# A change to a kernel

A Trainium2 kernel in Tile for eight cores. Each change is traced through the code before it is run; then its result is given, and at the end why.

## The inputs

From the reference program:

~~~python
D_MODEL = 2048
BATCH = 1
SEQ = 512
DEPTH = 1
N_MIXERS = 3
PLE_DIM = 256
D_FF = 4 * D_MODEL
CHUNK = 64
EPS = 1e-6
GLA_HEADS = 4
GLA_DK = D_MODEL // 2 // GLA_HEADS
GLA_DV = D_MODEL // GLA_HEADS
GLA_GATE_RANK = 16
GLA_GATE_NORM = 16.0
HGRN_EXPAND = 128
HGRN_HEADS = D_MODEL // HGRN_EXPAND
HGRN_DK = HGRN_EXPAND
HGRN_DV = D_MODEL // HGRN_HEADS
SSM_EXPAND = 2
SSM_DINNER = SSM_EXPAND * D_MODEL
SSM_HEADDIM = 64
SSM_HEADS = SSM_DINNER // SSM_HEADDIM
SSM_GROUPS = 8
SSM_STATE = 128
SSM_CONV = 4
SSM_CONV_DIM = SSM_DINNER + 2 * SSM_GROUPS * SSM_STATE
N_GLA = len(range(0, DEPTH, N_MIXERS))
N_HGRN = len(range(1, DEPTH, N_MIXERS))
N_SSM = len(range(2, DEPTH, N_MIXERS))
kernel_name = 'hybrid_gla_hgrn2_mamba2_trunk'
~~~

The reference program's inputs, by name, type and shape, before any split over the cores:

~~~text
x: bfloat16 [1, 512, 2048]
p: bfloat16 [1, 1, 512, 256]
norm_mix: bfloat16 [1, 2048]
norm_mlp: bfloat16 [1, 2048]
norm_ple: bfloat16 [1, 2048]
norm_final: bfloat16 [2048]
w_up: bfloat16 [1, 2048, 8192]
w_down: bfloat16 [1, 8192, 2048]
w_ple_proj: bfloat16 [1, 256, 2048]
w_ple_gate: bfloat16 [1, 2048, 2048]
gla_w_in: bfloat16 [1, 2048, 6160]
gla_w_gk2: bfloat16 [1, 16, 1024]
gla_b_gk: bfloat16 [1, 1024]
gla_gn: bfloat16 [1, 512]
gla_w_out: bfloat16 [1, 2048, 2048]
hgrn_lb_logits: bfloat16 [1, 2048]
hgrn_w_in: bfloat16 [0, 2048, 8192]
hgrn_gn: bfloat16 [0, 128]
hgrn_w_out: bfloat16 [0, 2048, 2048]
ssm_w_in: bfloat16 [0, 2048, 10304]
ssm_conv_w: bfloat16 [0, 4, 6144]
ssm_conv_b: bfloat16 [0, 6144]
ssm_dt_bias: bfloat16 [0, 64]
ssm_a_log: bfloat16 [0, 64]
ssm_d: bfloat16 [0, 64]
ssm_norm: bfloat16 [0, 4096]
ssm_w_out: bfloat16 [0, 4096, 2048]
~~~

## The kernel

This version passes the check below. Parts that the changes do not touch are left out, as marked.

~~~python
import ml_dtypes
import numpy as np
from concourse import bass, mybir
from concourse.replica_groups import get_cc_xor_peer_info
BF = mybir.dt.bfloat16
F32 = mybir.dt.float32
I32 = mybir.dt.int32
U16 = mybir.dt.uint16
AF = mybir.ActivationFunctionType
OP = mybir.AluOpType
AX = mybir.AxisListType
G = [list(range(8))]
EPS = 1e-6
D = 2048
NLV = 8
def input_shard_spec():
    c8 = ("core_a", "core_b", "hbm")
    return {
        "norm_mlp": (None, c8),
        "norm_ple": (None, c8),
        "norm_final": (c8,),
        "w_up": (None, None, c8),
        "w_down": (None, c8, None),
        "w_ple_proj": (None, None, c8),
        "w_ple_gate": (None, None, c8),
        "gla_w_gk2": (None, None, c8),
        "gla_b_gk": (None, c8),
        "gla_gn": (None, "hbm"),
        "gla_w_out": (None, None, c8),
    }
# ... lines 31 to 39 left out
def _run(g):
    for _ in g:
        pass
def _mix(a, b, na, nb):
    da = db = False
    while not (da and db):
        for _ in range(na):
            if not da:
                da = next(a, StopIteration) is StopIteration
        for _ in range(nb):
            if not db:
                db = next(b, StopIteration) is StopIteration
def _take(g, n):
    for _ in range(n):
        next(g, None)
def kernel(tc, ins, outs):
    nc = tc.nc
    V, S, PE, PL, SY = nc.vector, nc.scalar, nc.tensor, nc.gpsimd, nc.sync
    out = outs[0]
    pid = SY.partition_id()
    x_in = ins["x"][0]
    w_in = ins["gla_w_in"][0].rearrange("(k p) n -> p k n", p=128)
    def kview(ap):
        return ap.rearrange("(k p) n -> p k n", p=128)
# ... lines 64 to 68 left out
    with tc.sbuf_pool(name="per", bufs=1) as per, tc.psum_pool(name="ps", bufs=1) as psp:
        def psb():
            return psp.tile([128, 512], F32, name="big", tag="big", bufs=4)
        def pst(dt=BF):
            return psp.tile([128, 1024 if dt == BF else 512], dt, name="tr", tag="tr", bufs=2)
        def pss():
            return psp.tile([128, 512], F32, name="sm", tag="sm", bufs=2)
        def rsqrt_g(pool, ss, n, scale, nm, res, iters=2):
            x = pool.tile([128, n], F32, name="nwx_" + nm, bufs=2)
            y = pool.tile([128, n], F32, name="nwy_" + nm, bufs=2)
            t = pool.tile([128, n], F32, name="nwt_" + nm, bufs=2)
            res.append(y)
            V.tensor_scalar(x[:], ss, scale, EPS, OP.mult, OP.add)
            yield
            V.tensor_scalar(y[:].bitcast(I32), x[:].bitcast(I32), 1, None, OP.logical_shift_right)
            yield
            V.tensor_scalar(y[:].bitcast(I32), y[:].bitcast(I32), -1.0, float(0x5F3759DF), OP.mult, OP.add)
            yield
            for _ in range(iters):
                if n == 1:
                    V.scalar_tensor_tensor(t[:], y[:], x[:], y[:], OP.mult, OP.mult)
                else:
                    V.tensor_tensor(t[:], y[:], y[:], OP.mult)
                    yield
                    V.tensor_tensor(t[:], t[:], x[:], OP.mult)
                yield
                V.tensor_scalar(t[:], t[:], -0.5, 1.5, OP.mult, OP.add)
                yield
                V.tensor_tensor(y[:], y[:], t[:], OP.mult)
                yield
        def wait_for(late, early):
            tc.add_manual_dep(late.ins, early.ins.name, mybir.DependencyInfo(mybir.DependencyClass.Sync, mybir.DependencyReason.DATA),
                              reason="load order")
        wout = per.tile([128, 16, 256], BF, name="wout")
        wup = per.tile([128, 16, 1024], BF, name="wup")
        wple = per.tile([128, 2, 256], BF, name="wple")
        wdnA = per.tile([128, 4, 2048], BF, name="wdnA")
        og_r = per.tile([128, 16, 512], BF, name="og_r")
        hm_r = per.tile([128, 16, 512], BF, name="hm_r")
        at_r = per.tile([128, 1280], BF, name="at_r")
        ss1_r = per.tile([128, 2, 8, 2], F32, name="ss1_r")
        ss2_r = per.tile([128, 2, 8, 2], F32, name="ss2_r")
        ident = per.tile([128, 128], BF, name="ident")
        nv = per.tile([128, 20], F32, name="nv")
        gnh = per.tile([128, 2], F32, name="gnh")
        h1 = per.tile([128, 4, 256], F32, name="h1")
        xo = per.tile([128, 4, 256], BF, name="xo")
        r2 = per.tile([128, 2, 2], F32, name="r2")
        pleh = per.tile([128, 4, 256], F32, name="pleh")
        nfin = per.tile([128, 256], BF, name="nfin")
        nmlp = per.tile([128, 256], BF, name="nmlp")
        nple = per.tile([128, 256], BF, name="nple")
        p1_cm = tc.sbuf_pool(name="p1", bufs=1)
        p1 = p1_cm.__enter__()
        identf = p1.tile([128, 128], F32, name="identf")
        ones_b = p1.tile([128, 128], BF, name="ones_b")
        xT = p1.tile([128, 16, 512], BF, name="xT")
        wv = p1.tile([128, 16, 272], BF, name="wv")
        wq = p1.tile([128, 16, 128], BF, name="wq")
        wk = p1.tile([128, 16, 128], BF, name="wk")
        wog = p1.tile([128, 16, 256], BF, name="wog")
        pin = p1.tile([128, 4, 256], BF, name="pin")
        pT = p1.tile([128, 2, 512], BF, name="pT")
        wgk = p1.tile([16, 128], BF, name="wgk")
        masks = p1.tile([128, 7, 128], BF, name="masks")
        nrows = p1.tile([20, 128], BF, name="nrows")
        ones_f = p1.tile([128, 256], F32, name="ones_f")
        nbgk = p1.tile([128, 1], F32, name="nbgk")
        ssx = p1.tile([128, 4], F32, name="ssx")
        v = p1.tile([128, 4, 256], BF, name="v")
        Rb = p1.tile([128, 512], F32, name="Rb")
        Bc = p1.tile([128, 512], F32, name="Bc")
        kT = p1.tile([128, 512], BF, name="kT")
        qT = p1.tile([128, 512], BF, name="qT")
        og = p1.tile([128, 2, 512], BF, name="og")
        atp = p1.tile([128, 1280], BF, name="atp")
        att = p1.tile([128, 1280], BF, name="att")
        p1a_cm = tc.sbuf_pool(name="p1a", bufs=1)
        p1a = p1a_cm.__enter__()
        xs = p1a.tile([128, 4, 2048], BF, name="xs")
# ... lines 149 to 151 left out
        S.dma_start(out=nrows[0:16, :], in_=ins["norm_mix"][0].rearrange("(k p) -> k p", p=128))
        S.dma_start(out=nrows[16:18, :], in_=ins["gla_gn"][0].rearrange("(k p) -> k p", p=128))
        S.dma_start(out=nrows[18:19, :], in_=ins["gla_b_gk"][:, :])
        S.dma_start(out=nrows[19:20, :], in_=ins["gla_b_gk"][:, :])
        SY.dma_start(out=ident[:], in_=ident_d[:])
        for tb in range(2):
            SY.dma_start(out=xs[:, tb, :], in_=x_in[tb * 128:(tb + 1) * 128, :])
        for j in range(2):
            SY.dma_start(out=wv[:, 8 * j:8 * j + 8, 0:256], in_=w_in[:, 8 * j:8 * j + 8, bass.ds(pid * 256 + 2048, 256)])
            if j == 0:
                SY.dma_start(out=wv[:, :, 256:272], in_=w_in[:, :, 6144:6160])
        SY.dma_start(out=identf[:], in_=identf_d[:])
        SY.dma_start(out=wgk[:], in_=ins["gla_w_gk2"][0])
        for tb in range(2, 4):
            SY.dma_start(out=xs[:, tb, :], in_=x_in[tb * 128:(tb + 1) * 128, :])
        SY.dma_start(out=wk[:], in_=w_in[:, :, bass.ds(pid * 128 + 1024, 128)])
        SY.dma_start(out=wq[:], in_=w_in[:, :, bass.ds(pid * 128, 128)])
        SY.dma_start(out=masks[:].rearrange("p l t -> p (l t)"), in_=masks_d[:])
# ... lines 170 to 185 left out
        wz = p1a.tile([128, 512], BF, name="wz")
        wz2 = p1a.tile([128, 8], BF, name="wz2")
# ... lines 188 to 201 left out
        def hsl(h):
            return slice(256 * h, 256 * h + 256)
        def xt_group(h, g, on_act):
            hs = hsl(h)
            tp = pst()
            for kk in range(4):
                for u in range(2):
                    PE.transpose(tp[:, kk * 256 + u * 128:kk * 256 + u * 128 + 128],
                                 xs[:, 2 * h + u, (4 * g + kk) * 128:(4 * g + kk + 1) * 128], ident[:])
            if on_act:
                for kk in range(4):
                    S.activation(xT[:, 4 * g + kk, hs], tp[:, kk * 256:kk * 256 + 256], AF.Copy, scale=nv[:, 4 * g + kk:4 * g + kk + 1])
            else:
                V.tensor_tensor(xT[:, 4 * g:4 * g + 4, hs], tp[:].rearrange("p (k t) -> p k t", k=4),
                                nv[:, 4 * g:4 * g + 4].unsqueeze(2).to_broadcast([128, 4, 256]), OP.mult)
        def xsq(tb):
            junk = p1a.tile([128, 2048], BF, name="junk", bufs=1)
            S.activation(junk[:], xs[:, tb, :], AF.Square, accum_out=ssx[:, tb:tb + 1])
        def rx_g(h):
            return rsqrt_g(p1, ssx[:, 2 * h:2 * h + 2], 2, 1.0 / D, "x", rx)
        vps = {}
        def v_mm(h):
            hs = hsl(h)
            vps[h] = [psb() for _ in range(2)]
            for k in range(16):
                for u in range(2):
                    PE.matmul(vps[h][u][:, 0:272], xT[:, k, hs][:, u * 128:u * 128 + 128], wv[:, k, :], start=(k == 0), stop=(k == 15))
                yield
        def rb(h):
            rps = pss()
            for u in range(2):
                dg = p1b.tile([128, 128], F32, name="dg", bufs=2)
                V.tensor_scalar(dg[:], identf[:], rx[h][:, u:u + 1], None, OP.mult)
                PE.matmul(rps[:, u * 128:(u + 1) * 128], ones_f[:, 0:128], dg[:], start=True, stop=True)
            V.tensor_copy(Rb[:, hsl(h)], rps[:, 0:256])
        def v_evac(h):
            for u in range(2):
                S.activation(v[:, 2 * h + u, :], vps[h][u][:, 0:256], AF.Copy, scale=rx[h][:, u:u + 1])
        def gk1(h):
            lr = p1b.tile([128, 2, 16], BF, name="lr", bufs=2)
            for u in range(2):
                V.tensor_scalar(lr[:, u, :], vps[h][u][:, 256:272], rx[h][:, u:u + 1], None, OP.mult)
            tp = pss()
            tv = tp[:].bitcast(BF)
            for u in range(2):
                PE.transpose(tv[0:16, u * 128:(u + 1) * 128], lr[:, u, :], ident[:])
            lrT = p1b.tile([16, 256], BF, name="lrT", bufs=2)
            V.tensor_copy(lrT[:], tv[0:16, 0:256])
            return lrT
        def gk2(h, lrT):
            zp = pss()
            PE.matmul(zp[:, 0:256], wgk[:], lrT[:], start=True, stop=True)
            sp = p1b.tile([128, 256], F32, name="sp", bufs=2)
            S.activation(sp[:], zp[:, 0:256], AF.Softplus, bias=nbgk[:], scale=-1.0)
            return sp
        def gk3(h, sp):
            V.tensor_tensor_scan(Bc[:, hsl(h)], ones_f[:], sp[:], 0.0, OP.mult, OP.add)
        def mm_fm(h, w, j, ps, c):
            for k in range(16):
                PE.matmul(ps[:, c:c + 256], w[:, k, j * 128:(j + 1) * 128], xT[:, k, hsl(h)], start=(k == 0), stop=(k == 15))
                yield
        def kq_evac(h, ps, dst, sc):
            V.scalar_tensor_tensor(dst[:, hsl(h)], ps[:, 0:256], sc, Rb[:, hsl(h)], OP.mult, OP.mult)
        def og_evac(h, gp):
            hs = hsl(h)
            gt = p1b.tile([128, 2, 256], F32, name="gt", bufs=1)
            th = p1b.tile([128, 2, 256], F32, name="th", bufs=1)
            V.tensor_tensor(gt[:], gp[:].rearrange("p (j t) -> p j t", j=2), Rb[:, hs].unsqueeze(1).to_broadcast([128, 2, 256]), OP.mult)
            S.activation(th[:], gt[:], AF.Tanh, scale=0.5)
            V.scalar_tensor_tensor(og[:, :, hs], th[:], 1.0, gt[:], OP.add, OP.mult)
        E_ = {}
        def decay(h, g):
            eng = V if g == 0 else PL
            hs = hsl(h)
            dt_ = p1b.tile([128, 4, 256], F32, name="dt_", bufs=2)
            e = p1b.tile([128, 4, 256], BF, name="e", bufs=4)
            for i in range(4):
                L = 2 << (4 * g + i)
                H = L // 2
                n = 256 // L
                Bv = Bc[:, hs].rearrange("p (n l) -> p n l", l=L)
                dv = dt_[:, i, :].rearrange("p (n l) -> p n l", l=L)
                mid = Bv[:, :, H - 1:H].to_broadcast([128, n, H])
                eng.tensor_tensor(dv[:, :, 0:H], Bv[:, :, 0:H], mid, OP.subtract)
                eng.tensor_tensor(dv[:, :, H:L], mid, Bv[:, :, H:L], OP.subtract)
            S.activation(e[:], dt_[:], AF.Exp, scale=1.0 / 16.0)
            for i in range(4):
                E_[h, 4 * g + i + 1] = e[:, i, :]
        def decay9(h):
            hs = hsl(h)
            e9 = p1b.tile([128, 256], BF, name=f"e9{h}")
            if h == 0:
                d9 = p1b.tile([128, 256], F32, name="d9")
                PL.tensor_tensor(d9[:], Bc[:, hs], Bc[:, 255:256].to_broadcast([128, 256]), OP.subtract)
                S.activation(e9[:], d9[:], AF.Exp, scale=1.0 / 16.0)
            else:
                S.activation(e9[:], Bc[:, hs], AF.Exp, scale=-1.0 / 16.0)
            E_[h, 9] = e9
        def att_g(h):
# ... lines 301 to 303 left out
            def scaled(l):
                L = 1 << l
                H = L // 2
                xl = p1b.tile([128, 256], BF, name="xl", bufs=4)
                xv = xl[:].rearrange("p (n l) -> p n l", l=L)
                ev = E_[h, l].rearrange("p (n l) -> p n l", l=L)
                V.tensor_tensor(xv[:, :, 0:H], ev[:, :, 0:H], kT[:, hs].rearrange("p (n l) -> p n l", l=L)[:, :, 0:H], OP.mult)
                V.tensor_tensor(xv[:, :, H:L], ev[:, :, H:L], qT[:, hs].rearrange("p (n l) -> p n l", l=L)[:, :, H:L], OP.mult)
                return xl
# ... lines 313 to 355 left out
            if h == 1:
                x9k = p1b.tile([128, 256], BF, name="x9k")
                x9q = p1b.tile([128, 256], BF, name="x9q")
# ... lines 359 to 365 left out
        def acs(h):
            return slice(0, 384) if h == 0 else slice(384, 1280)
        def send_att(h):
            cs = acs(h)
            for arm in tc.SwitchCoreId([mybir.EngineType.Pool], n=128):
                p = get_cc_xor_peer_info(int(arm.logical), 1)
                cc.remote_dma(at_r[:, cs], atp[:, cs], remote_sem=cc.sems[h], pid=p.peer_pid,
                              routing_id=p.peer_routing_id, dma_engine_mask=p.peer_dma_mask)
                cc.wait_inc(cc.sems[h], bin(p.peer_dma_mask).count("1"), acquire=[at_r[:, cs]])
        def att_sum(h):
            cs = acs(h)
            V.tensor_tensor(att[:, cs], atp[:, cs], at_r[:, cs], OP.add)
        def o_half(h):
            hs = hsl(h)
            c0 = 384 * h
            ob = p1b.tile([128, 2, 256], BF, name="ob", bufs=2)
            sq = p1b.tile([128, 2, 256], BF, name="sq", bufs=2)
            op = psb()
            for j in range(2):
                js = slice(j * 128, (j + 1) * 128)
                for u in range(2):
                    tt = 2 * h + u
                    mm = [(v[:, tt, js], att[:, c0 + u * 128:c0 + u * 128 + 128])]
                    if u == 1:
                        mm.append((v[:, tt - 1, js], att[:, c0 + 256:c0 + 384]))
                    if h == 1:
                        for s in range(2):
                            mm.append((v[:, s, js], att[:, 768 + s * 256 + u * 128:768 + s * 256 + u * 128 + 128]))
                    for i, (a, b_) in enumerate(mm):
                        PE.matmul(op[:, j * 256 + u * 128:j * 256 + (u + 1) * 128], a, b_, start=(i == 0), stop=(i == len(mm) - 1))
            for j in range(2):
                V.scalar_tensor_tensor(ob[:, j, :], op[:, j * 256:(j + 1) * 256], gnh[:, j:j + 1], og[:, j, hs], OP.mult, OP.mult)
            S.activation(sq[:].rearrange("p j t -> p (j t)"), op[:], AF.Square)
            inc = cc.remote_dma_broadcast_einops(
                og_r[:].rearrange("p (r c) t -> p r c t", r=8)[:, :, :, hs], ob[:], remote_sem=cc.sems[2 + h], repeat="R p c t -> S p R c t")
            cc.wait_inc(cc.sems[2 + h], inc, acquire=[og_r[:, :, hs]])
            sp_ = pss()
            for u in range(2):
                for j in range(2):
                    PE.matmul(sp_[:, u:u + 1], sq[:, j, u * 128:(u + 1) * 128], ones_b[:, 0:1], start=(j == 0), stop=(j == 1))
            ssb = p1b.tile([128, 2], F32, name="ssb", bufs=2)
            S.copy(ssb[:], sp_[:, 0:2])
            inc = cc.remote_dma_broadcast_einops(ss1_r[:, h], ssb[:], remote_sem=cc.sems[4 + h], repeat="R p c -> S p R c")
            cc.wait_inc(cc.sems[4 + h], inc, acquire=[ss1_r[:, h]])
        rh = {}
        def rh_g(h):
            sr = per.tile([128, 4, 2], F32, name="sr", bufs=2)
            sv = ss1_r[:, h].rearrange("p (a b) c -> p a b c", b=2)
            V.tensor_tensor(sr[:], sv[:, :, 0, :], sv[:, :, 1, :], OP.add)
            rh[h] = []
            yield from rsqrt_g(per, sr[:].rearrange("p a c -> p (a c)"), 8, 1.0 / 512.0, "h", rh[h])
        hT_ = {}
        def wout_g(h):
            hT = per.tile([128, 2, 256], BF, name="hT", bufs=2)
            ssc = per.tile([128, 2], F32, name="ssc", bufs=2)
            hT_[h] = (hT, ssc)
            tp = pss()
            tpv = tp[:].bitcast(BF)
            def tail(u, tb):
                hb = per.tile([128, 256], BF, name="hb", bufs=2)
                V.tensor_tensor(hb[:], h1[:, tb, :], nmlp[:], OP.mult)
                for c in range(2):
                    PE.transpose(tpv[:, c * 256 + u * 128:c * 256 + u * 128 + 128], hb[:, c * 128:(c + 1) * 128], ident[:])
                jk = per.tile([128, 256], BF, name="jk", bufs=1)
                S.activation(jk[:], h1[:, tb, :], AF.Square, accum_out=ssc[:, u:u + 1])
            for u in range(2):
                tb = 2 * h + u
                for hp in range(2):
                    ps = psb()
                    for w in range(2):
                        hd = 2 * hp + w
                        for k in range(4):
                            PE.matmul(ps[:, w * 256:(w + 1) * 256], og_r[:, 4 * hd + k, tb * 128:(tb + 1) * 128], wout[:, 4 * hd + k, :], start=(k == 0), stop=(k == 3))
                            yield
                    if u == 1 and hp == 0:
                        tail(0, tb - 1)
                    for w in range(2):
                        hd = 2 * hp + w
                        V.scalar_tensor_tensor(h1[:, tb, :], ps[:, w * 256:(w + 1) * 256], rh[h][0][:, 2 * hd + u:2 * hd + u + 1],
                                               xo[:, tb, :] if hd == 0 else h1[:, tb, :], OP.mult, OP.add)
            tail(1, tb)
            V.tensor_copy(hT[:].rearrange("p c t -> p (c t)"), tpv[:, 0:512])
        def send_h1(h):
            hT, ssc = hT_[h]
            hs = hsl(h)
            inc = cc.remote_dma_broadcast_einops(
                hm_r[:].rearrange("p (r c) t -> p r c t", r=8)[:, :, :, hs], hT[:], remote_sem=cc.sems[6 + h], repeat="R p c t -> S p R c t")
            cc.wait_inc(cc.sems[6 + h], inc, acquire=[hm_r[:, :, hs]])
            inc = cc.remote_dma_broadcast_einops(ss2_r[:, h], ssc[:], remote_sem=cc.sems[8 + h], repeat="R p c -> S p R c")
            cc.wait_inc(cc.sems[8 + h], inc, acquire=[ss2_r[:, h]])
        def ple_all():
            for c in range(2):
                tp = pst()
                for tb in range(4):
                    PE.transpose(tp[:, tb * 128:(tb + 1) * 128], pin[:, tb, c * 128:(c + 1) * 128], ident[:])
                S.copy(pT[:, c, :], tp[:, 0:512])
            for tb in range(4):
                pp = pss()
                for c in range(2):
                    PE.matmul(pp[:, 0:256], pT[:, c, tb * 128:(tb + 1) * 128], wple[:, c, :], start=(c == 0), stop=(c == 1))
                S.activation(pleh[:, tb, :], pp[:, 0:256], AF.Copy, scale=0.5)
# ... lines 467 to 471 left out
        xsq(1)
        xt_group(0, 2, False)
        xt_group(0, 3, False)
        g = v_mm(0)
        _take(g, 12)
        _run(rx_g(0))
        _run(g)
        xsq(2)
        xsq(3)
        xt_group(1, 0, False)
        xt_group(1, 1, True)
        p1b_cm = tc.sbuf_pool(name="p1b", bufs=1, reuse_waits="tile")
        p1b = None
        xt_group(1, 2, False)
        xt_group(1, 3, True)
        p1a_cm.__exit__(None, None, None)
        p1b = p1b_cm.__enter__()
        lrT = gk1(0)
        rb(0)
        kp = psb()
        g = mm_fm(0, wk, 0, kp, 0)
        _take(g, 8)
        sp = gk2(0, lrT)
        v_evac(0)
        _run(g)
        gk3(0, sp)
        kq_evac(0, kp, kT, 1.0)
        decay(0, 1)
        decay(0, 0)
        decay9(0)
        qp = psb()
        g = mm_fm(0, wq, 0, qp, 0)
        _mix(g, rx_g(1), 3, 2)
        kq_evac(0, qp, qT, 1.0 / 16.0)
        _mix(v_mm(1), att_g(0), 2, 1)
        send_att(0)
        lrT = gk1(1)
        rb(1)
        gp = psb()
        g = mm_fm(0, wog, 0, gp, 0)
        _take(g, 8)
        sp = gk2(1, lrT)
        v_evac(1)
        _run(g)
        gk3(1, sp)
        decay(1, 1)
        decay(1, 0)
        decay9(1)
        _run(mm_fm(0, wog, 1, gp, 256))
        og_evac(0, gp)
        att_sum(0)
        kp = psb()
        _run(mm_fm(1, wk, 0, kp, 0))
        o_half(0)
        kq_evac(1, kp, kT, 1.0)
        qp = psb()
        _run(mm_fm(1, wq, 0, qp, 0))
        kq_evac(1, qp, qT, 1.0 / 16.0)
        a = att_g(1)
        _take(a, 3)
        _run(rh_g(0))
        _mix(wout_g(0), a, 4, 1)
        send_att(1)
        send_h1(0)
        gp = psb()
        _run(mm_fm(1, wog, 0, gp, 0))
        _run(mm_fm(1, wog, 1, gp, 256))
        og_evac(1, gp)
        att_sum(1)
        o_half(1)
        ple_all()
        p1b_cm.__exit__(None, None, None)
        p1_cm.__exit__(None, None, None)
        with tc.sbuf_pool(name="p2", bufs=1, reuse_waits="tile") as p2:
            wdnB = p2.tile([128, 4, 2048], BF, name="wdnB")
            wgate = p2.tile([128, 16, 256], BF, name="wgate")
            aT = p2.tile([128, 8, 512], BF, name="aT")
            a2a_r = [p2.tile([128, 8, 256], BF, name=f"a2a_r{t}") for t in range(4)]
            h2_r = [p2.tile([128, 16, 128], BF, name=f"h2_r{t}") for t in range(4)]
            f_r = [og_r[:, 4 * t:4 * t + 4, :].rearrange("p a (b f) -> p (a b) f", f=256) for t in range(4)]
            ss3_r = p2.tile([128, 4, 8], F32, name="ss3_r")
            ss4_r = p2.tile([128, 4, 8], F32, name="ss4_r")
            def up_g(h, mps):
                hs = hsl(h)
                for mp in mps:
                    up = psb()
                    for u in range(2):
                        m = 2 * mp + u
                        for k in range(16):
                            PE.matmul(up[:, u * 256:(u + 1) * 256], wup[:, k, m * 128:(m + 1) * 128], hm_r[:, k, hs], start=(k == 0), stop=(k == 15))
                    rl = p2.tile([128, 512], F32, name="rl", bufs=2)
                    S.activation(rl[:], up[:], AF.Relu)
                    V.tensor_tensor(aT[:, 2 * mp:2 * mp + 2, hs], rl[:].rearrange("p (u t) -> p u t", u=2), up[:].rearrange("p (u t) -> p u t", u=2), OP.mult)
            up_g(0, range(0, 1))
            _run(rh_g(1))
            _run(wout_g(1))
            send_h1(1)
            cc_cm.__exit__(None, None, None)
            up_g(0, range(1, 4))
            mark = S.copy(r2[:, 0, :], ss1_r[:, 0, 0, :])
            first = len(big)
            for j in range(4):
# ... lines 574 to 579 left out
            for t in range(4):
                PL.memset(f_r[t], 0.0)
            PL.memset(ss4_r[:], 0.0)
            up_g(1, range(4))
            r2s = p2.tile([128, 2, 2], F32, name="r2s")
            V.tensor_reduce(r2s[:], ss2_r[:].rearrange("p h r c -> p h c r"), AX.X, OP.add)
            V.tensor_scalar(r2s[:], r2s[:], 1.0 / D, EPS, OP.mult, OP.add)
            V.reciprocal(r2[:], r2s[:])
            h2s = [p2.tile([128, 256], F32, name=f"h2_{t}") for t in range(4)]
            def down(tb):
                ts = slice(tb * 128, (tb + 1) * 128)
                rr = r2[:, tb // 2, tb % 2:tb % 2 + 1]
                ds_ = p2.tile([128, 2048], BF, name="ds_", bufs=2)
                for n in range(4):
                    dp = psb()
                    for k in range(8):
                        w = wdnA[:, k, n * 512:(n + 1) * 512] if k < 4 else wdnB[:, k - 4, n * 512:(n + 1) * 512]
                        PE.matmul(dp[:], aT[:, k, ts], w, start=(k == 0), stop=(k == 7))
                        yield
                    if n % 2:
                        S.activation(ds_[:, n * 512:(n + 1) * 512], dp[:], AF.Copy, scale=rr)
                    else:
                        V.tensor_scalar(ds_[:, n * 512:(n + 1) * 512], dp[:], rr, None, OP.mult)
                inc = c2.remote_dma_broadcast_einops(a2a_r[tb][:], ds_[:].rearrange("p (s f) -> p s f", s=8), remote_sem=c2.sems[5 * tb], rearrange="R p S f -> S p R f")
                c2.wait_inc(c2.sems[5 * tb], inc, acquire=[a2a_r[tb][:]])
            def h2_sum(tb):
                hq = pss()
                for r in range(8):
                    PE.matmul(hq[:, 0:256], ident[:], a2a_r[tb][:, r, :], start=(r == 0), stop=(r == 7))
                V.tensor_tensor(h2s[tb][:], hq[:, 0:256], h1[:, tb, :], OP.add)
                hb = p2.tile([128, 256], BF, name="hb2", bufs=2)
                V.tensor_tensor(hb[:], h2s[tb][:], nple[:], OP.mult)
                jk = p2.tile([128, 256], BF, name="jk2", bufs=2)
                ss3 = p2.tile([128, 1], F32, name="ss3", bufs=2)
                S.activation(jk[:], h2s[tb][:], AF.Square, accum_out=ss3[:])
                yield
                tp = pst()
                for c in range(2):
                    PE.transpose(tp[:, c * 128:(c + 1) * 128], hb[:, c * 128:(c + 1) * 128], ident[:])
                hg = p2.tile([128, 2, 128], BF, name="hg", bufs=2)
                V.tensor_copy(hg[:].rearrange("p c t -> p (c t)"), tp[:, 0:256])
                inc = c2.remote_dma_broadcast_einops(h2_r[tb][:].rearrange("p (r c) t -> p r c t", r=8), hg[:], remote_sem=c2.sems[5 * tb + 1], repeat="R p c t -> S p R c t")
                c2.wait_inc(c2.sems[5 * tb + 1], inc, acquire=[h2_r[tb][:]])
                inc = c2.remote_dma_broadcast_einops(ss3_r[:, tb, :].unsqueeze(2), ss3[:], remote_sem=c2.sems[5 * tb + 2], repeat="R p c -> S p R c")
                c2.wait_inc(c2.sems[5 * tb + 2], inc, acquire=[ss3_r[:, tb, :]])
            def gate(tb):
                gp = psb()
                for k in range(16):
                    PE.matmul(gp[:, 0:256], h2_r[tb][:, k, :], wgate[:, k, :], start=(k == 0), stop=(k == 15))
                r3s = p2.tile([128, 1], F32, name="r3s", bufs=2)
                V.tensor_reduce(r3s[:], ss3_r[:, tb, :], AX.X, OP.add)
                r3 = []
                _run(rsqrt_g(p2, r3s[:], 1, 1.0 / D, "3", r3))
                r3h = p2.tile([128, 1], F32, name="r3h", bufs=2)
                V.tensor_scalar(r3h[:], r3[0][:], 0.5, None, OP.mult)
                sg = p2.tile([128, 256], F32, name="sg", bufs=2)
                S.activation(sg[:], gp[:, 0:256], AF.Tanh, scale=r3h[:])
                V.scalar_tensor_tensor(sg[:], sg[:], 1.0, pleh[:, tb, :], OP.add, OP.mult)
                V.tensor_tensor(sg[:], sg[:], h2s[tb][:], OP.add)
                V.tensor_tensor(f_r[tb][:, 0, :], sg[:], nfin[:], OP.mult)
                jk = p2.tile([128, 256], BF, name="jk2", bufs=2)
                S.activation(jk[:], sg[:], AF.Square, accum_out=ss4_r[:, tb, 0:1])
                for arm in tc.SwitchCoreId([mybir.EngineType.Pool], n=128):
                    me = int(arm.logical)
                    r = me % 8
                    if r:
                        p = get_cc_xor_peer_info(me, r)
                        kw = dict(pid=p.peer_pid, routing_id=p.peer_routing_id, dma_engine_mask=p.peer_dma_mask)
                        c2.remote_dma(f_r[tb][:, r, :], f_r[tb][:, 0, :], remote_sem=c2.sems[5 * tb + 3], **kw)
                        c2.remote_dma(ss4_r[:, tb, r:r + 1], ss4_r[:, tb, 0:1], remote_sem=c2.sems[5 * tb + 4], **kw)
                    else:
                        n = sum(bin(get_cc_xor_peer_info(me ^ s, s).peer_dma_mask).count("1") for s in range(1, 8))
                        c2.wait_inc(c2.sems[5 * tb + 3], n, acquire=[f_r[tb]])
                        c2.wait_inc(c2.sems[5 * tb + 4], n, acquire=[ss4_r[:, tb, :]])
            def final(tb):
                r4s = p2.tile([128, 1], F32, name="r4s", bufs=2)
                V.tensor_reduce(r4s[:], ss4_r[:, tb, :], AX.X, OP.add)
                r4 = []
                _run(rsqrt_g(p2, r4s[:], 1, 1.0 / D, "4", r4))
                res = f_r[tb].rearrange("p r f -> p (r f)")
                V.tensor_scalar(res, res, r4[0][:], None, OP.mult)
                SY.dma_start(out=out[0, tb * 128:(tb + 1) * 128, :], in_=res)
            with tc.collective(replica_groups=G, shared_outs=[t[:] for t in a2a_r + h2_r] + [og_r[:], ss3_r[:], ss4_r[:]], sems=20) as c2:
                _run(down(0))
                for t in (1, 2, 3):
                    g = down(t)
                    _take(g, 13)
                    s = h2_sum(t - 1)
                    next(s)
                    _take(g, 4)
                    _run(s)
                    _run(g)
                    if t > 1:
                        gate(t - 2)
                s = h2_sum(3)
                gate(2)
                final(0)
                next(s)
                final(1)
                _run(s)
                final(2)
                gate(3)
                final(3)
    order.__exit__(None, None, None)
~~~

## The check

Each version is built for the chip and then run in the instruction-level simulator with its race detector on. The run must end, and the outputs must be finite and agree with the reference within bounds. A version can fail by a data race, a semaphore race, a deadlock, NaN or inf, wrong values, a read of memory that it has not written, or a refusal by the build. The simulator fills memory that was never written with NaN and refuses most reads of bytes that still belong to an earlier tile. Tile gives a tile its slot at its first write; tiles of one tag take their slots in the order in which the code first writes them, while other ready work may be reordered; a deadlock over slots is found when the kernel is built.

## Change 1, to the kernel above

~~~diff
--- before.py
+++ after.py
@@ -12,7 +12,7 @@
 G = [list(range(8))]
 EPS = 1e-6
 D = 2048
-NLV = 8
+RC = (2.1893295583298267, -2.1917119826271994, 1.3154334852142027, -0.3130518062062385)
 def input_shard_spec():
     c8 = ("core_a", "core_b", "hbm")
     return {
@@ -73,29 +73,31 @@
             return psp.tile([128, 1024 if dt == BF else 512], dt, name="tr", tag="tr", bufs=2)
         def pss():
             return psp.tile([128, 512], F32, name="sm", tag="sm", bufs=2)
-        def rsqrt_g(pool, ss, n, scale, nm, res, iters=2):
+        def rsqrt_g(pool, ss, n, scale, nm, res):
             x = pool.tile([128, n], F32, name="nwx_" + nm, bufs=2)
             y = pool.tile([128, n], F32, name="nwy_" + nm, bufs=2)
+            h = pool.tile([128, n], F32, name="nwh_" + nm, bufs=2)
             t = pool.tile([128, n], F32, name="nwt_" + nm, bufs=2)
             res.append(y)
             V.tensor_scalar(x[:], ss, scale, EPS, OP.mult, OP.add)
             yield
-            V.tensor_scalar(y[:].bitcast(I32), x[:].bitcast(I32), 1, None, OP.logical_shift_right)
-            yield
-            V.tensor_scalar(y[:].bitcast(I32), y[:].bitcast(I32), -1.0, float(0x5F3759DF), OP.mult, OP.add)
-            yield
-            for _ in range(iters):
-                if n == 1:
-                    V.scalar_tensor_tensor(t[:], y[:], x[:], y[:], OP.mult, OP.mult)
-                else:
-                    V.tensor_tensor(t[:], y[:], y[:], OP.mult)
-                    yield
-                    V.tensor_tensor(t[:], t[:], x[:], OP.mult)
+            V.tensor_scalar(y[:].bitcast(I32), x[:].bitcast(I32), -0.5, float(0x5F3759DF), OP.mult, OP.add)
+            yield
+            if n == 1:
+                V.scalar_tensor_tensor(h[:], y[:], x[:], y[:], OP.mult, OP.mult)
+            else:
+                V.tensor_tensor(h[:], y[:], y[:], OP.mult)
                 yield
-                V.tensor_scalar(t[:], t[:], -0.5, 1.5, OP.mult, OP.add)
-                yield
-                V.tensor_tensor(y[:], y[:], t[:], OP.mult)
-                yield
+                V.tensor_tensor(h[:], h[:], x[:], OP.mult)
+            yield
+            V.tensor_scalar(t[:], h[:], RC[3], RC[2], OP.mult, OP.add)
+            yield
+            V.tensor_tensor(t[:], t[:], h[:], OP.mult)
+            yield
+            V.scalar_tensor_tensor(t[:], t[:], RC[1], h[:], OP.add, OP.mult)
+            yield
+            V.scalar_tensor_tensor(y[:], t[:], RC[0], y[:], OP.add, OP.mult)
+            yield
         def wait_for(late, early):
             tc.add_manual_dep(late.ins, early.ins.name, mybir.DependencyInfo(mybir.DependencyClass.Sync, mybir.DependencyReason.DATA),
                               reason="load order")
@@ -156,14 +158,15 @@
         SY.dma_start(out=ident[:], in_=ident_d[:])
         for tb in range(2):
             SY.dma_start(out=xs[:, tb, :], in_=x_in[tb * 128:(tb + 1) * 128, :])
-        for j in range(2):
+        def load_wv(j):
             SY.dma_start(out=wv[:, 8 * j:8 * j + 8, 0:256], in_=w_in[:, 8 * j:8 * j + 8, bass.ds(pid * 256 + 2048, 256)])
-            if j == 0:
-                SY.dma_start(out=wv[:, :, 256:272], in_=w_in[:, :, 6144:6160])
+        load_wv(0)
+        SY.dma_start(out=wv[:, :, 256:272], in_=w_in[:, :, 6144:6160])
+        for tb in range(2, 4):
+            SY.dma_start(out=xs[:, tb, :], in_=x_in[tb * 128:(tb + 1) * 128, :])
+        load_wv(1)
         SY.dma_start(out=identf[:], in_=identf_d[:])
         SY.dma_start(out=wgk[:], in_=ins["gla_w_gk2"][0])
-        for tb in range(2, 4):
-            SY.dma_start(out=xs[:, tb, :], in_=x_in[tb * 128:(tb + 1) * 128, :])
         SY.dma_start(out=wk[:], in_=w_in[:, :, bass.ds(pid * 128 + 1024, 128)])
         SY.dma_start(out=wq[:], in_=w_in[:, :, bass.ds(pid * 128, 128)])
         SY.dma_start(out=masks[:].rearrange("p l t -> p (l t)"), in_=masks_d[:])
@@ -230,7 +233,7 @@
         def rb(h):
             rps = pss()
             for u in range(2):
-                dg = p1b.tile([128, 128], F32, name="dg", bufs=2)
+                dg = p1.tile([128, 128], F32, name="dg", bufs=2)
                 V.tensor_scalar(dg[:], identf[:], rx[h][:, u:u + 1], None, OP.mult)
                 PE.matmul(rps[:, u * 128:(u + 1) * 128], ones_f[:, 0:128], dg[:], start=True, stop=True)
             V.tensor_copy(Rb[:, hsl(h)], rps[:, 0:256])
@@ -238,20 +241,37 @@
             for u in range(2):
                 S.activation(v[:, 2 * h + u, :], vps[h][u][:, 0:256], AF.Copy, scale=rx[h][:, u:u + 1])
         def gk1(h):
-            lr = p1b.tile([128, 2, 16], BF, name="lr", bufs=2)
+            lr = p1.tile([128, 2, 16], BF, name="lr", bufs=2)
             for u in range(2):
                 V.tensor_scalar(lr[:, u, :], vps[h][u][:, 256:272], rx[h][:, u:u + 1], None, OP.mult)
             tp = pss()
             tv = tp[:].bitcast(BF)
             for u in range(2):
                 PE.transpose(tv[0:16, u * 128:(u + 1) * 128], lr[:, u, :], ident[:])
-            lrT = p1b.tile([16, 256], BF, name="lrT", bufs=2)
+            lrT = p1.tile([16, 256], BF, name="lrT", bufs=1)
             V.tensor_copy(lrT[:], tv[0:16, 0:256])
             return lrT
+        def decay_subs0(h):
+            hs = hsl(h)
+            dt_ = p1b.tile([128, 4, 256], F32, name="dt_", bufs=2)
+            e = p1b.tile([128, 4, 256], BF, name="e", bufs=4)
+            for i in range(4):
+                L = 2 << i
+                H = L // 2
+                n = 256 // L
+                Bv = Bc[:, hs].rearrange("p (n l) -> p n l", l=L)
+                dv = dt_[:, i, :].rearrange("p (n l) -> p n l", l=L)
+                mid = Bv[:, :, H - 1:H].to_broadcast([128, n, H])
+                V.tensor_tensor(dv[:, :, 0:H], Bv[:, :, 0:H], mid, OP.subtract)
+                yield
+                V.tensor_tensor(dv[:, :, H:L], mid, Bv[:, :, H:L], OP.subtract)
+                yield
+                E_[h, i + 1] = e[:, i, :]
+            S.activation(e[:], dt_[:], AF.Exp, scale=1.0 / 16.0)
         def gk2(h, lrT):
             zp = pss()
             PE.matmul(zp[:, 0:256], wgk[:], lrT[:], start=True, stop=True)
-            sp = p1b.tile([128, 256], F32, name="sp", bufs=2)
+            sp = p1.tile([128, 256], F32, name="sp", bufs=1)
             S.activation(sp[:], zp[:, 0:256], AF.Softplus, bias=nbgk[:], scale=-1.0)
             return sp
         def gk3(h, sp):
@@ -270,23 +290,21 @@
             S.activation(th[:], gt[:], AF.Tanh, scale=0.5)
             V.scalar_tensor_tensor(og[:, :, hs], th[:], 1.0, gt[:], OP.add, OP.mult)
         E_ = {}
-        def decay(h, g):
-            eng = V if g == 0 else PL
+        def decay1(h):
             hs = hsl(h)
             dt_ = p1b.tile([128, 4, 256], F32, name="dt_", bufs=2)
             e = p1b.tile([128, 4, 256], BF, name="e", bufs=4)
             for i in range(4):
-                L = 2 << (4 * g + i)
+                L = 32 << i
                 H = L // 2
                 n = 256 // L
                 Bv = Bc[:, hs].rearrange("p (n l) -> p n l", l=L)
                 dv = dt_[:, i, :].rearrange("p (n l) -> p n l", l=L)
                 mid = Bv[:, :, H - 1:H].to_broadcast([128, n, H])
-                eng.tensor_tensor(dv[:, :, 0:H], Bv[:, :, 0:H], mid, OP.subtract)
-                eng.tensor_tensor(dv[:, :, H:L], mid, Bv[:, :, H:L], OP.subtract)
+                PL.tensor_tensor(dv[:, :, 0:H], Bv[:, :, 0:H], mid, OP.subtract)
+                PL.tensor_tensor(dv[:, :, H:L], mid, Bv[:, :, H:L], OP.subtract)
+                E_[h, 5 + i] = e[:, i, :]
             S.activation(e[:], dt_[:], AF.Exp, scale=1.0 / 16.0)
-            for i in range(4):
-                E_[h, 4 * g + i + 1] = e[:, i, :]
         def decay9(h):
             hs = hsl(h)
             e9 = p1b.tile([128, 256], BF, name=f"e9{h}")
@@ -375,11 +393,13 @@
         def att_sum(h):
             cs = acs(h)
             V.tensor_tensor(att[:, cs], atp[:, cs], at_r[:, cs], OP.add)
-        def o_half(h):
+        sq_ = {}
+        def o_mm(h):
             hs = hsl(h)
             c0 = 384 * h
-            ob = p1b.tile([128, 2, 256], BF, name="ob", bufs=2)
-            sq = p1b.tile([128, 2, 256], BF, name="sq", bufs=2)
+            ob = p1b.tile([128, 2, 256], BF, name="ob", bufs=1)
+            sq = p1b.tile([128, 2, 256], BF, name="sq", bufs=1)
+            sq_[h] = sq
             op = psb()
             for j in range(2):
                 js = slice(j * 128, (j + 1) * 128)
@@ -399,6 +419,8 @@
             inc = cc.remote_dma_broadcast_einops(
                 og_r[:].rearrange("p (r c) t -> p r c t", r=8)[:, :, :, hs], ob[:], remote_sem=cc.sems[2 + h], repeat="R p c t -> S p R c t")
             cc.wait_inc(cc.sems[2 + h], inc, acquire=[og_r[:, :, hs]])
+        def o_ss(h):
+            sq = sq_[h]
             sp_ = pss()
             for u in range(2):
                 for j in range(2):
@@ -421,13 +443,15 @@
             hT_[h] = (hT, ssc)
             tp = pss()
             tpv = tp[:].bitcast(BF)
-            def tail(u, tb):
+            def scaled(u, tb):
                 hb = per.tile([128, 256], BF, name="hb", bufs=2)
                 V.tensor_tensor(hb[:], h1[:, tb, :], nmlp[:], OP.mult)
+                jk = per.tile([128, 256], BF, name="jk", bufs=1)
+                S.activation(jk[:], h1[:, tb, :], AF.Square, accum_out=ssc[:, u:u + 1])
+                return hb
+            def turned(u, hb):
                 for c in range(2):
                     PE.transpose(tpv[:, c * 256 + u * 128:c * 256 + u * 128 + 128], hb[:, c * 128:(c + 1) * 128], ident[:])
-                jk = per.tile([128, 256], BF, name="jk", bufs=1)
-                S.activation(jk[:], h1[:, tb, :], AF.Square, accum_out=ssc[:, u:u + 1])
             for u in range(2):
                 tb = 2 * h + u
                 for hp in range(2):
@@ -437,13 +461,15 @@
                         for k in range(4):
                             PE.matmul(ps[:, w * 256:(w + 1) * 256], og_r[:, 4 * hd + k, tb * 128:(tb + 1) * 128], wout[:, 4 * hd + k, :], start=(k == 0), stop=(k == 3))
                             yield
-                    if u == 1 and hp == 0:
-                        tail(0, tb - 1)
+                    if u == 1 and hp == 1:
+                        turned(0, hb)
                     for w in range(2):
                         hd = 2 * hp + w
                         V.scalar_tensor_tensor(h1[:, tb, :], ps[:, w * 256:(w + 1) * 256], rh[h][0][:, 2 * hd + u:2 * hd + u + 1],
                                                xo[:, tb, :] if hd == 0 else h1[:, tb, :], OP.mult, OP.add)
-            tail(1, tb)
+                hb = scaled(u, tb)
+            yield
+            turned(1, hb)
             V.tensor_copy(hT[:].rearrange("p c t -> p (c t)"), tpv[:, 0:512])
         def send_h1(h):
             hT, ssc = hT_[h]
@@ -472,74 +498,92 @@
         xsq(1)
         xt_group(0, 2, False)
         xt_group(0, 3, False)
-        g = v_mm(0)
-        _take(g, 12)
+        vm = v_mm(0)
+        _take(vm, 8)
         _run(rx_g(0))
-        _run(g)
         xsq(2)
+        xt_group(1, 0, False)
+        _take(vm, 2)
+        xt_group(1, 1, True)
+        _take(vm, 3)
+        xt_group(1, 2, False)
+        _take(vm, 2)
+        xt_group(1, 3, False)
+        _run(vm)
         xsq(3)
-        xt_group(1, 0, False)
-        xt_group(1, 1, True)
+        p1a_cm.__exit__(None, None, None)
         p1b_cm = tc.sbuf_pool(name="p1b", bufs=1, reuse_waits="tile")
-        p1b = None
-        xt_group(1, 2, False)
-        xt_group(1, 3, True)
-        p1a_cm.__exit__(None, None, None)
         p1b = p1b_cm.__enter__()
+        kp, qp = psb(), psb()
+        g = mm_fm(0, wk, 0, kp, 0)
+        _take(g, 4)
         lrT = gk1(0)
+        _take(g, 4)
+        sp = gk2(0, lrT)
         rb(0)
-        kp = psb()
-        g = mm_fm(0, wk, 0, kp, 0)
-        _take(g, 8)
-        sp = gk2(0, lrT)
         v_evac(0)
         _run(g)
+        kq_evac(0, kp, kT, 1.0)
         gk3(0, sp)
-        kq_evac(0, kp, kT, 1.0)
-        decay(0, 1)
-        decay(0, 0)
+        decay1(0)
+        _run(mm_fm(0, wq, 0, qp, 0))
+        _mix(decay_subs0(0), rx_g(1), 1, 1)
         decay9(0)
-        qp = psb()
-        g = mm_fm(0, wq, 0, qp, 0)
-        _mix(g, rx_g(1), 3, 2)
         kq_evac(0, qp, qT, 1.0 / 16.0)
-        _mix(v_mm(1), att_g(0), 2, 1)
+        vm = v_mm(1)
+        _take(vm, 3)
+        _mix(vm, att_g(0), 3, 2)
         send_att(0)
-        lrT = gk1(1)
-        rb(1)
         gp = psb()
         g = mm_fm(0, wog, 0, gp, 0)
-        _take(g, 8)
+        _take(g, 5)
+        lrT = gk1(1)
+        _take(g, 5)
         sp = gk2(1, lrT)
+        rb(1)
         v_evac(1)
         _run(g)
         gk3(1, sp)
-        decay(1, 1)
-        decay(1, 0)
+        decay1(1)
+        _run(decay_subs0(1))
         decay9(1)
         _run(mm_fm(0, wog, 1, gp, 256))
         og_evac(0, gp)
         att_sum(0)
         kp = psb()
         _run(mm_fm(1, wk, 0, kp, 0))
-        o_half(0)
+        o_mm(0)
         kq_evac(1, kp, kT, 1.0)
         qp = psb()
         _run(mm_fm(1, wq, 0, qp, 0))
+        o_ss(0)
         kq_evac(1, qp, qT, 1.0 / 16.0)
         a = att_g(1)
-        _take(a, 3)
+        gp = psb()
+        g = mm_fm(1, wog, 0, gp, 0)
+        _take(g, 4)
+        for _ in range(6):
+            _take(a, 1)
+            _take(g, 2)
+        _run(g)
         _run(rh_g(0))
-        _mix(wout_g(0), a, 4, 1)
+        w = wout_g(0)
+        for _ in range(4):
+            _take(a, 1)
+            _take(w, 3)
+        _run(a)
         send_att(1)
+        _take(w, 33 - 12)
+        g = mm_fm(1, wog, 1, gp, 256)
+        _take(g, 14)
+        _run(w)
         send_h1(0)
-        gp = psb()
-        _run(mm_fm(1, wog, 0, gp, 0))
-        _run(mm_fm(1, wog, 1, gp, 256))
+        _run(g)
         og_evac(1, gp)
         att_sum(1)
-        o_half(1)
         ple_all()
+        o_mm(1)
+        o_ss(1)
         p1b_cm.__exit__(None, None, None)
         p1_cm.__exit__(None, None, None)
         with tc.sbuf_pool(name="p2", bufs=1, reuse_waits="tile") as p2:
@@ -559,15 +603,21 @@
                         m = 2 * mp + u
                         for k in range(16):
                             PE.matmul(up[:, u * 256:(u + 1) * 256], wup[:, k, m * 128:(m + 1) * 128], hm_r[:, k, hs], start=(k == 0), stop=(k == 15))
+                            yield
                     rl = p2.tile([128, 512], F32, name="rl", bufs=2)
                     S.activation(rl[:], up[:], AF.Relu)
                     V.tensor_tensor(aT[:, 2 * mp:2 * mp + 2, hs], rl[:].rearrange("p (u t) -> p u t", u=2), up[:].rearrange("p (u t) -> p u t", u=2), OP.mult)
-            up_g(0, range(0, 1))
+            u0 = up_g(0, range(4))
+            _take(u0, 40)
+            w = wout_g(1)
+            _take(w, 1)
             _run(rh_g(1))
-            _run(wout_g(1))
+            _take(w, 32)
+            _take(u0, 16)
+            _run(w)
             send_h1(1)
             cc_cm.__exit__(None, None, None)
-            up_g(0, range(1, 4))
+            _run(u0)
             mark = S.copy(r2[:, 0, :], ss1_r[:, 0, 0, :])
             first = len(big)
             for j in range(4):
@@ -580,7 +630,9 @@
             for t in range(4):
                 PL.memset(f_r[t], 0.0)
             PL.memset(ss4_r[:], 0.0)
-            up_g(1, range(4))
+            c2_cm = tc.collective(replica_groups=G, shared_outs=[t[:] for t in a2a_r + h2_r] + [og_r[:], ss3_r[:], ss4_r[:]], sems=20)
+            c2 = c2_cm.__enter__()
+            _run(up_g(1, range(4)))
             r2s = p2.tile([128, 2, 2], F32, name="r2s")
             V.tensor_reduce(r2s[:], ss2_r[:].rearrange("p h r c -> p h c r"), AX.X, OP.add)
             V.tensor_scalar(r2s[:], r2s[:], 1.0 / D, EPS, OP.mult, OP.add)
@@ -622,62 +674,78 @@
                 c2.wait_inc(c2.sems[5 * tb + 1], inc, acquire=[h2_r[tb][:]])
                 inc = c2.remote_dma_broadcast_einops(ss3_r[:, tb, :].unsqueeze(2), ss3[:], remote_sem=c2.sems[5 * tb + 2], repeat="R p c -> S p R c")
                 c2.wait_inc(c2.sems[5 * tb + 2], inc, acquire=[ss3_r[:, tb, :]])
-            def gate(tb):
+            def gate_mm(tb):
                 gp = psb()
                 for k in range(16):
                     PE.matmul(gp[:, 0:256], h2_r[tb][:, k, :], wgate[:, k, :], start=(k == 0), stop=(k == 15))
+                return gp
+            def gate_r(tb):
                 r3s = p2.tile([128, 1], F32, name="r3s", bufs=2)
                 V.tensor_reduce(r3s[:], ss3_r[:, tb, :], AX.X, OP.add)
                 r3 = []
                 _run(rsqrt_g(p2, r3s[:], 1, 1.0 / D, "3", r3))
                 r3h = p2.tile([128, 1], F32, name="r3h", bufs=2)
                 V.tensor_scalar(r3h[:], r3[0][:], 0.5, None, OP.mult)
+                return r3h
+            def gate_post(tb, gp, r3h):
                 sg = p2.tile([128, 256], F32, name="sg", bufs=2)
                 S.activation(sg[:], gp[:, 0:256], AF.Tanh, scale=r3h[:])
                 V.scalar_tensor_tensor(sg[:], sg[:], 1.0, pleh[:, tb, :], OP.add, OP.mult)
                 V.tensor_tensor(sg[:], sg[:], h2s[tb][:], OP.add)
-                V.tensor_tensor(f_r[tb][:, 0, :], sg[:], nfin[:], OP.mult)
                 jk = p2.tile([128, 256], BF, name="jk2", bufs=2)
                 S.activation(jk[:], sg[:], AF.Square, accum_out=ss4_r[:, tb, 0:1])
+                V.tensor_tensor(f_r[tb][:, 0, :], sg[:], nfin[:], OP.mult)
                 for arm in tc.SwitchCoreId([mybir.EngineType.Pool], n=128):
                     me = int(arm.logical)
                     r = me % 8
                     if r:
                         p = get_cc_xor_peer_info(me, r)
                         kw = dict(pid=p.peer_pid, routing_id=p.peer_routing_id, dma_engine_mask=p.peer_dma_mask)
+                        c2.remote_dma(ss4_r[:, tb, r:r + 1], ss4_r[:, tb, 0:1], remote_sem=c2.sems[5 * tb + 4], **kw)
                         c2.remote_dma(f_r[tb][:, r, :], f_r[tb][:, 0, :], remote_sem=c2.sems[5 * tb + 3], **kw)
-                        c2.remote_dma(ss4_r[:, tb, r:r + 1], ss4_r[:, tb, 0:1], remote_sem=c2.sems[5 * tb + 4], **kw)
                     else:
                         n = sum(bin(get_cc_xor_peer_info(me ^ s, s).peer_dma_mask).count("1") for s in range(1, 8))
+                        c2.wait_inc(c2.sems[5 * tb + 4], n, acquire=[ss4_r[:, tb, :]])
                         c2.wait_inc(c2.sems[5 * tb + 3], n, acquire=[f_r[tb]])
-                        c2.wait_inc(c2.sems[5 * tb + 4], n, acquire=[ss4_r[:, tb, :]])
-            def final(tb):
-                r4s = p2.tile([128, 1], F32, name="r4s", bufs=2)
-                V.tensor_reduce(r4s[:], ss4_r[:, tb, :], AX.X, OP.add)
+            def final_r(t0, n):
+                r4s = p2.tile([128, n], F32, name=f"r4s{t0}")
+                V.tensor_reduce(r4s[:], ss4_r[:, t0:t0 + n, :], AX.X, OP.add)
                 r4 = []
-                _run(rsqrt_g(p2, r4s[:], 1, 1.0 / D, "4", r4))
+                _run(rsqrt_g(p2, r4s[:], n, 1.0 / D, f"4{t0}", r4))
+                return r4[0]
+            def final(tb, r4, on_act):
                 res = f_r[tb].rearrange("p r f -> p (r f)")
-                V.tensor_scalar(res, res, r4[0][:], None, OP.mult)
+                if on_act:
+                    S.activation(res, res, AF.Copy, scale=r4)
+                else:
+                    V.tensor_scalar(res, res, r4, None, OP.mult)
                 SY.dma_start(out=out[0, tb * 128:(tb + 1) * 128, :], in_=res)
-            with tc.collective(replica_groups=G, shared_outs=[t[:] for t in a2a_r + h2_r] + [og_r[:], ss3_r[:], ss4_r[:]], sems=20) as c2:
-                _run(down(0))
-                for t in (1, 2, 3):
-                    g = down(t)
-                    _take(g, 13)
-                    s = h2_sum(t - 1)
-                    next(s)
-                    _take(g, 4)
-                    _run(s)
-                    _run(g)
-                    if t > 1:
-                        gate(t - 2)
-                s = h2_sum(3)
-                gate(2)
-                final(0)
+            _run(down(0))
+            for t in (1, 2, 3):
+                g = down(t)
+                _take(g, 17)
+                s = h2_sum(t - 1)
                 next(s)
-                final(1)
+                _take(g, 5)
                 _run(s)
-                final(2)
-                gate(3)
-                final(3)
+                _run(g)
+                if t == 2:
+                    r3h = gate_r(0)
+                    gate_post(0, gate_mm(0), r3h)
+            r3h = gate_r(1)
+            gate_post(1, gate_mm(1), r3h)
+            r3h = gate_r(2)
+            gate_post(2, gate_mm(2), r3h)
+            s = h2_sum(3)
+            next(s)
+            _run(s)
+            r4 = final_r(0, 3)
+            final(0, r4[:, 0:1], True)
+            r3h = gate_r(3)
+            final(1, r4[:, 1:2], False)
+            gate_post(3, gate_mm(3), r3h)
+            final(2, r4[:, 2:3], True)
+            r4 = final_r(3, 1)
+            final(3, r4[:], False)
+            c2_cm.__exit__(None, None, None)
     order.__exit__(None, None, None)
~~~

### Trace

1. The diff in order.
- `NLV` goes and `RC` comes.
- `rsqrt_g`: one seed op, a cubic, new tag `nwh_`.
- Loads: `load_wv(1)` moves behind `xs` blocks 2 and 3.
- `dg`, `lr`, `lrT`, `sp` move to `p1`; `lrT` and `sp` drop to one buffer.
- `decay` splits into `decay_subs0` (V, generator) and `decay1` (Pool).
- `o_half` splits into `o_mm` and `o_ss`; `ob` and `sq` drop to one buffer.
- `wout_g`: `tail` splits into `scaled` and `turned`, with one more yield.
- Main sequence is re-interleaved; `kp, qp` are made together; `gp` of half 1 is opened early.
- `up_g` becomes a generator; `c2` is entered before `up_g(1, ...)`.
- `gate` splits in three; `ss4_r` is sent before `f_r`; `final_r(0, 3)` is batched; two `final` scalings go to ScalarE.

2. `NLV`: no printed line of either version reads it. `_masks` and parts of `att_g` are left out, so nothing more can be said of it.

3. Is the seed right? Before: shift by one, then `-1.0` and the magic number. Now int32 bits are multiplied by `-0.5` and the number is added, in fp32. The bits are near 1e9, so rounding moves the seed by some tens of units in its last place, far less than the seed's own error. `h = y*y*x`. Then `t = RC[3]*h + RC[2]`, `t*h`, `(t + RC[1])*h`, `(t + RC[0])*y`. At h = 1: 2.189330 - 2.191712 + 1.315433 - 0.313052 = 1.000000. At h = 0.93: 1.024295, 0.952595, -1.239117, -1.152379, 1.036951, against 1/sqrt(0.93) = 1.036952. Both `n` paths write `h` before it is read, and no op takes two PSUM inputs. The values hold.

4. Loads. Both halves of `wv[:, :, 0:256]` and columns 256 to 271 still get one write each. `v_mm(0)` reads k = 8 only after the eighth `next`, and Tile orders that read behind `load_wv(1)`, whose DMA is still traced before it. `load_wv` reads `pid` and `w_in`, both defined. Orders added in left-out lines are not visible.

5. Moved tiles. `lrT(1)` needs the slot of `lrT(0)`, whose reader is the matmul in `gk2(0)`, issued long before `gk1(1)`. `sp(1)` needs `sp(0)`, whose reader is `gk3(0)`, also earlier. `ob(1)` waits for the send of `ob(0)`; `sq(1)` for the matmuls of `o_ss(0)`, which precede `o_mm(1)`. No later instruction is needed to free a slot. Growth of `p1` is about 2.7 KiB per partition while `p1b` loses more. The `per` pool already receives new tags (`sr`, `hT`) while upper pools are open, in lines that run.

6. First phase, `big` with four slots. `vps[0]` holds two. `_take(vm, ...)` counts 8, 2, 3, 2 make 15, and `_run(vm)` ends with k = 15. `xt_group(1, ...)` writes `xT` columns 256 to 511 while `v_mm(0)` reads 0 to 255. `xsq(3)` is the last use of `xs` before `p1a` exits. `kp` is first written in `mm_fm(0, wk...)`, `qp` in `mm_fm(0, wq...)`: four slots at most. `gk1(0)` and `v_evac(0)` free the first two; both `kq_evac` calls free the others before `vps[1]` is written. The two engines reading one `vps` bank are serialized by Tile.

7. Decay. Does anything read `e` before its exponential? `E_` is filled with slices before `S.activation(e[:], ...)`, but those are only views; `att_g(0)` is started after `_mix(decay_subs0(0), rx_g(1), 1, 1)` runs both to the end. Levels: L = 2, 4, 8, 16 go to keys 1 to 4, and `32 << i` gives 32 to 256 for keys 5 to 8. Four `e` buffers cover two halves times two groups. `rx[1]` exists before `gk1(1)`.

8. Half 1 with `gp` held. `gp` takes one `big` slot from its first `wog` matmul to `og_evac(1, gp)`. `kp`, `qp` and `op` are read out before. `wout_g(0)` holds one `ps` at a time. That leaves two for `att_g(1)`; how many it uses is left out, but in both versions `att_g(0)` runs while `vps[1]` holds two of four. The count therefore fits. The second group, `mm_fm(1, wog, 1, gp, 256)`, opens only after the first was run to its end; on the Trainium skill's PSUM page a first matmul clears bits over the bank and not data, so columns 0 to 255 survive.

9. `wout_g` yields 4 x 8 = 32, plus the one before `turned(1, hb)`, so 33. For half 0: 4 x 3 = 12, then 21, stopping at that last yield; `_run(w)` finishes. In u = 1, hp = 1, `turned(0, hb)` still sees the `hb` of u = 0, as `scaled(1, ...)` reassigns it after. `tpv` columns 0-127 and 256-383, then 128-255 and 384-511, are all written before the copy of 0:512. The `sm` slot is taken at `turned(0)`, and only `wog` or `up_g` matmuls lie between, which use `big`. For half 1: 1 + 32 = 33, with `rh_g(1)` run after the first matmul and before `rh[1][0]` is evaluated at the ninth step.

10. `up_g(0, range(4))`: the 33rd `next` evacuates mp = 0 and starts mp = 1; 40 leaves eight matmuls in. 16 more reach 24 there, `_run(u0)` does the rest. One `up` and one `ps` live: two slots. The broadcast of `send_h1(1)` fills columns 256 to 511 of `hm_r`; `u0` reads 0 to 255. `_run(up_g(1, range(4)))` does consume the new generator.

11. Does the earlier `c2` entry let a peer write too soon? The memsets of `f_r` and `ss4_r` stand before the entry, and the last reader of `og_r`, `wout_g(1)`, precedes them. `up_g(1)` touches `hm_r`, `wup`, `aT`, `rl`, none shared. `cc` has exited. The arguments are unchanged and the exit follows the last `final`.

12. Tail. Each h2 sum precedes its gate: `h2_sum(0)` in t = 1, gate 0 in t = 2; `h2_sum(2)` in t = 3, then gates 1 and 2. `down` takes 17 + 5, then the rest of 32. `final_r(0, 3)` reads `ss4_r[:, 0:3, :]`, whose three waits on sems 4, 9 and 14 stand in gates 0 to 2; peers' late writes for tb = 3 land outside it. Sends and waits swap order on separate semaphores with unchanged counts, so no wait can be met by another's increments. Sends come from cores with r nonzero and do not depend on core 0's waits, so no cycle arises.

13. In `final`, `S.activation(res, res, AF.Copy, scale=r4)` takes a [128, 1] fp32 scale, which ScalarE accepts, and reads and writes SBUF. Tags `r4s0`, `nwy_40` and `r4s3`, `nwy_43` differ, and `r4` of the first three lives until `final(2, ...)`. The name is rebound only afterwards.

14. Weighing: no fault found. The riskiest new access is the long-held `gp` beside `att_g(1)` and `wout_g(0)`, closed by the slot count of step 8, where one part is left out; next the earlier `c2` entry, closed by the memsets before it. The forecast is that the version should pass.

Verdict before the run: it passes the check (chance of passing: 82 in 100).

### Result

The version passed the check.

## Why change 1 passed

A near version failed with a data race:

~~~text
concourse.bass_interp.WorkerRaceCondition: Worker process crashed during simulation: 1 (exit code 1)
Worker 1 raised bass_rust.RaceCondition: Multi-core race on ss4_r_1469: prior op issued by core 0, current op issued by core 4 (detected on core 0)
WRITE(ss4_r_1469) without proper synchronization with prior op WRITE(ss4_r_1469) which is core 0 Pool instruction #27, but this WRITE is only synchronized with core 0 Pool instructions through #22.
Prior Instruction I-1709 :  PL Memset out=[dt.float32@ss4_r_1469_set:[[32, 128], [1, 32]]] mode=Const constant=0  update:S[Pool_88]+=4 layer=timed_kernel
[cut]
~~~

From that version to this one:

~~~diff
--- before.py
+++ after.py
@@ -619,6 +619,4 @@
             cc_cm.__exit__(None, None, None)
             _run(u0)
-            c2_cm = tc.collective(replica_groups=G, shared_outs=[t[:] for t in a2a_r + h2_r] + [og_r[:], ss3_r[:], ss4_r[:]], sems=20)
-            c2 = c2_cm.__enter__()
             mark = S.copy(r2[:, 0, :], ss1_r[:, 0, 0, :])
             first = len(big)
@@ -633,4 +631,6 @@
                 PL.memset(f_r[t], 0.0)
             PL.memset(ss4_r[:], 0.0)
+            c2_cm = tc.collective(replica_groups=G, shared_outs=[t[:] for t in a2a_r + h2_r] + [og_r[:], ss3_r[:], ss4_r[:]], sems=20)
+            c2 = c2_cm.__enter__()
             _run(up_g(1, range(4)))
             r2s = p2.tile([128, 2, 2], F32, name="r2s")
~~~

The easiest place to break is the early entry of `c2`. `f_r` lies in `og_r`, and `f_r` and `ss4_r` are zeroed by five Pool memsets, ending with `PL.memset(ss4_r[:], 0.0)`. Later, cores with nonzero `r` push a column, `c2.remote_dma(ss4_r[:, tb, r:r + 1], ...)`, into core 0's copy. If such a push came before the memset, the zero would erase it, so every peer's send must be ordered behind core 0's memsets.

Here `c2 = c2_cm.__enter__()` stands right after that memset. In the near version it stood before the memsets. The message reports core 4's write to `ss4_r` synchronized with core 0's Pool only through #22, while the `ss4_r` memset is #27. The gap 23 to 27 equals the five memsets; that pairing is likely, as only #27 is named. The rule, inferred from message and code: entering the collective orders peers' writes behind core 0's accesses issued before the entry to the buffers in `shared_outs`, here the Pool memsets, and not behind accesses issued after it. The `wait_inc` calls do not help, since they order core 0's later accesses to the buffers in `acquire`, and the memset is an earlier one.

The passing kernel before the change was protected by its `with tc.collective(...)` standing after the memsets and `up_g(1, range(4))`. Now only `up_g(1)` and the `r2` work have moved inside; the printed lines show them touching no buffer in the `shared_outs` of `c2`. No chip run is shown.

The trace in hindsight. The forecast was right. Step 11 decided it: it put the memsets before the entry, which is exactly what the near version lacked, though it did not say that the entry is what makes peers wait. Step 14 ranked this second, behind the held `gp`.

Step 3 is false in "= 1.000000": the four printed coefficients sum to 0.9999993, and the rounded terms in the step give 0.999999. Its 1.036951 at h = 0.93 also comes from rounded terms; the printed coefficients give 1.036950. The conclusion stands.

Step 8 rested on the left-out `att_g` lines for the number of PSUM slots, and its "therefore" does not follow: it carried the count of `att_g(0)` over to `att_g(1)`, which has an extra `if h == 1:` part. The pass settles that the build found no slot deadlock. Steps 2 and 4 also left doubts to lines not printed; this run's pass settles them for the check.

To carry over. When a collective's entry is moved earlier, list every local read and write, memsets included, that has to come before the peers' writes to the same bytes, and check that each is issued before the entry.
